# Gated feed-forward layers around a state-space mixer with convolution and pooling

A Trainium2 kernel in Tile, and a series of changes to it. Each change is traced through the code, then its result is given.

The kernel handles the tokens as two halves of 512 and 576 columns and passes them through a feed-forward layer, an input projection, a chunked state-space scan and a second feed-forward layer. fp32 operands are split into high and low `F32R` parts (`wh`/`wl`, `hi`/`lo`), and TensorE sums their products in PSUM; most layers use the seven block products of `PRODUCTS`. Python generators wrapped in `Chain` decide the order in which instructions are traced, stepped by `tick()` against the estimated TensorE time `pe[0]`. Tiles of one tag share a fixed number of slots, for example three each for `wh` and `wl`, six for `wraw`, and eight PSUM banks divided between `pd` and `ps`. Tracked reads and writes, those of `hold` among them, order the engines, while `tc.issue_after` and `tc.keep_in_program_order` add scheduling order at chosen points.

## The inputs

The reference program's inputs, by name, type and shape:

~~~text
x_prompt: float32 [1, 1024, 1024]
x_sample: float32 [8, 8, 1024]
state_pool: float32 [1, 8, 15, 1024]
state_conv: float32 [1, 8, 3, 3072]
state_ssm: float32 [1, 8, 32, 64, 128]
norm_ffn1: float32 [1, 1024]
ffn1_w_in: float32 [1, 1024, 5632]
ffn1_w_out: float32 [1, 2816, 1024]
norm_mix: float32 [1, 1024]
w_in: float32 [1, 1024, 8224]
pool_w_group: float32 [1, 4, 256, 256]
pool_scale: float32 [1, 1024]
pool_w_out: float32 [1, 1024, 1024]
conv_w: float32 [1, 4, 3072]
conv_b: float32 [1, 3072]
dt_bias: float32 [1, 32]
a_log: float32 [1, 32]
d_skip: float32 [1, 32]
ssd_norm: float32 [1, 2048]
ssd_w_out: float32 [1, 2048, 1024]
w_o: float32 [1, 1024, 1024]
norm_ffn2: float32 [1, 1024]
ffn2_w_in: float32 [1, 1024, 5632]
ffn2_w_out: float32 [1, 2816, 1024]
norm_final: float32 [1024]
~~~

## The kernel

This version passes the check below. Parts that the changes do not touch are left out, as marked.

~~~python
from contextlib import ExitStack
import concourse.bass as bass
import concourse.tile as tile
from concourse import mybir
from concourse.masks import make_identity
from concourse._compat import with_exitstack
F32 = mybir.dt.float32
F32R = mybir.dt.float32r
I32 = mybir.dt.int32
AF = mybir.ActivationFunctionType
ALU = mybir.AluOpType
P = 128
D = 1024
KD = D // P
FF = 2816
NFF = FF // P
SEQ = 1024
NB, NT = 8, 8
NS = NB * NT
EPS = 1e-6
HIST = 15
CH = 128
NH, NG, HPG, HD, DS = 32, 4, 8, 64, 128
CONVD = 3072
OFF_U, OFF_Z, OFF_X, OFF_B, OFF_C = 0, 1024, 3072, 5120, 5632
OFF_DT, OFF_G0, OFF_G1 = 6144, 6176, 7200
HALVES = (0, 1)
NTOK = (512, 576)
PIECES = (((0, 512),), ((0, 288), (288, 576)), ((0, 256),), ((256, 576),))
HALF_OF = (0, 1, 1, 1)
NPAIR = (256, 288)
N_ACT, N_PAIR, N_BIG, N_PD = 42, 8, 3, 4
N_RAW, N_W = 6, 3
N_FX, N_S, N_PDF = 17, 4, 6
N_PLAIN, N_APART = (3, 2), 1
N_GATE = (6, 4)
PRODUCTS = (("1", 0), ("2", 1), ("6", 0), ("5", 2), ("7", 0), ("3", 2), ("4", 0))
N_FP = 4
STEP = (5.0, 3.8)
STEP_S = 1.0
POST, RIPE = 1.0, 3.0
GP = (1.5, 1.2)
HN_AT, HN_PACE, HN_R = 3.0, 3.0, 2.0
MP = 2.0
R_WAIT0 = 3.5
R_WAIT = 0.5
F_Y = 0.5
X1_AT = 4.0
T_AT, T_PACE = 2.0, 1.5
TURN_AT, CONST_AT = 60.0, 40.0
HP, HP_ST, HP_EV, HP_SC = 40, 0, 60, 80
SETS = (((0,), (1,), (2,), (3,)), ((0, 1), (2,), (3,)))
PART_AT, PART_W, PART_PACE = 20.0, 6.0, 3.0
NKK, NQ, NA = NFF // 2, 272, 32
ORDER2 = "4251736"
# ... lines 56 to 60 left out
IN_PAIRS = "457"
RES2 = {2: (0, (4, 5, 6, 7)), 3: (0, (0, 1, 2, 3)), 4: (1, (0, 1, 2, 3)), 5: (1, (4, 5, 6, 7))}
X_AT, X_PACE, X_LAG, X_LAG_END = 2.0, 1.6, 6, 4
RES_PACE = 3.0
SUM_PACE = 1.5
# ... lines 66 to 75 left out
):
    nc = tc.nc
    V, S, T, G = nc.vector, nc.scalar, nc.tensor, nc.gpsimd
    dma = nc.sync.dma_start
    cp = ctx.enter_context(tc.tile_pool(name="const", bufs=1))
    sp = ctx.enter_context(tc.tile_pool(name="work", bufs=2))
    dp = ctx.enter_context(tc.tile_pool(name="dram", bufs=1, space=bass.MemoryType.DRAM))
    uid = [0]
    def nm(s):
        uid[0] += 1
        return f"{s}_{uid[0]}"
    def act(shape=(P, 576), dt=F32, name="a"):
        return sp.tile(list(shape), dt, tag="act", bufs=N_ACT, name=nm(name))
    def pair(n, name="hl"):
        t = sp.tile([P, 2, 576], F32R, tag="pair", bufs=N_PAIR, name=nm(name))
        return t[:, 0, :n], t[:, 1, :n], t
    stage = {}
    def open_stage(name, npd):
        st = ExitStack()
        stage["p"] = st.enter_context(tc.tile_pool(name=name, bufs=2))
        stage["ps"] = st.enter_context(tc.tile_pool(name=name + "_psum", bufs=8, space=bass.MemoryType.PSUM))
        stage["npd"], stage["name"] = npd, name
        return st
    def big(dt=F32, name="b"):
        return stage["p"].tile([P, 4, 576], dt, tag="big", bufs=N_BIG, name=nm(name))
    def small(shape, name="s", bufs=2, dt=F32, pool=None):
        return (pool or stage["p"]).tile(list(shape), dt, tag=name, bufs=bufs, name=nm(name))
    def fx(dt=F32, name="x"):
        if stage["name"] == "mix":
            return act((P, 576), dt, name)
        return stage["p"].tile([P, 592], dt, tag="fx", bufs=N_FX, name=nm(name))
    def psum(tag="ps", name="ps"):
        npd = stage["npd"]
        return stage["ps"].tile([P, 512], F32, tag=tag, bufs=npd if tag == "pd" else 8 - npd, name=nm(name))
    pe = [0.0]
    chains = []
    class Chain:
        def __init__(self, gen, delay):
            self.gen, self.due, self.done = gen, pe[0] + delay, False
        def step(self):
            try:
                self.due = pe[0] + (next(self.gen) or 0.0)
            except StopIteration:
                self.done = True
                chains.remove(self)
    def start(gen, delay=0.0):
        c = Chain(gen, delay)
        chains.append(c)
        return c
# ... lines 125 to 133 left out
    def finish(c):
        while not c.done:
            c.step()
    def tick():
        while chains:
            c = min(chains, key=lambda q: q.due)
            if c.due > pe[0]:
                return
            c.step()
    def mm(out, lhsT, rhs, start=True, stop=True, free=False):
        T.matmul(out, lhsT, rhs, start=start, stop=stop, skip_group_check=free)
        pe[0] += max(out.free_size(), 64) / 2400.0 * (1 if rhs.dtype == F32R else 4)
# ... lines 146 to 148 left out
    def const(shape, src, name):
        t = cp.tile(list(shape), F32, tag=name, name=name)
        nc.scalar.dma_start(t, src)
        return t
    ident = cp.tile([P, P], F32, tag="ident", name="ident")
    make_identity(nc, ident)
    ones = cp.tile([P, P], F32, tag="ones", name="ones")
    G.memset(ones, 1.0)
    mhalf = cp.tile([P, 8], F32, tag="mhalf", name="mhalf")
# ... lines 158 to 173 left out
    cols = cp.tile([P, nr], F32, tag="cols", name="cols")
    def load_cols(lo_, hi_):
        rt = act((P, P), name="rows")
        at = 0
        for src, n in rows:
            if lo_ <= at < hi_:
                (dma if lo_ else nc.scalar.dma_start)(rt[at - lo_ : at - lo_ + n, :], src.rearrange("(k p) -> k p", p=P))
            at += n
        yield 8
        pt = psum("ps", "prow")
        tr(pt[:, : hi_ - lo_], rt[: hi_ - lo_, :], ident[: hi_ - lo_, : hi_ - lo_])
        V.tensor_copy(cols[:, lo_:hi_], pt[:, : hi_ - lo_])
    tri = cp.tile([P, P], F32, tag="tri", name="tri")
    strict = cp.tile([P, P], F32, tag="strict", name="strict")
    tri_s = cp.tile([NS, NS], F32, tag="tri_s", name="tri_s")
    strict_s = cp.tile([NS, NS], F32, tag="strict_s", name="strict_s")
    bsel = cp.tile([NS, NB], F32, tag="bsel", name="bsel")
    bsel3 = cp.tile([96, 4], F32, tag="bsel3", name="bsel3")
    invcnt = cp.tile([P, 16], F32, tag="invcnt", name="invcnt")
    dtb = cp.tile([NH, 1], F32, tag="dtb", name="dtb")
    Abc = cp.tile([P, NH], F32, tag="Abc", name="Abc")
    Dcol = cp.tile([P, 16], F32, tag="Dcol", name="Dcol")
    hp = [0]
    late = []
    def load_consts():
        yield from load_cols(nr0, nr1)
        yield from load_cols(nr1, nr)
        for t, src in ((tri, c_tri), (strict, c_strict), (tri_s, c_tri_s), (strict_s, c_strict_s), (bsel, c_bsel),
                       (invcnt, c_invcnt.partition_broadcast(P)), (dtb, dt_bias[0].rearrange("(h o) -> h o", o=1)),
                       (Abc, a_log[0].partition_broadcast(P))):
            hold(t, late[1][:1, 0, :1])
            dma(t, src)
        dsk = d_skip[0].rearrange("(q h) -> h q", h=2)
# ... lines 207 to 215 left out
    xspill = [[dp.tile([P, NTOK[h]], F32, tag=f"xs{h}_{m}", name=f"xspill{h}_{m}") for m in range(KD)] for h in HALVES]
    accd = [[dp.tile([P, NTOK[h]], F32, tag=f"ac{h}_{m}", name=f"accd{h}_{m}") for m in range(KD)] for h in HALVES]
    acs_d = [dp.tile([4, NH, CH], F32, tag=f"acsd{h}", name=f"acsd{h}") for h in HALVES]
    eac_d = [dp.tile([4, NH, CH], F32, tag=f"eacd{h}", name=f"eacd{h}") for h in HALVES]
    acs_sd = dp.tile([NH, NS], F32, tag="acssd", name="acssd")
    cd_sd = dp.tile([NH, NB], F32, tag="cdsd", name="cdsd")
    dtd_sd = dp.tile([NS, NH], F32, tag="dtdsd", name="dtdsd")
    def spill(name, n):
        return [[dp.tile([P, NTOK[h]], F32, tag=f"{name}{h}_{k}", name=f"{name}{h}_{k}") for k in range(n)] for h in HALVES]
    convd, zd, gd, dhd, dld = (spill(*a) for a in (("cv", 24), ("zd", 16), ("gd", 16), ("dh", KD), ("dl", KD)))
    xnd = [dp.tile([P, NTOK[0]], F32, tag=f"xn{k}", name=f"xnd{k}") for k in range(KD)]
    dtp = [dp.tile([P, 576], F32, tag=f"dtp{h}", name=f"dtp{h}") for h in HALVES]
    ahead = {}
    def hold(t, src):
        G.tensor_copy(t[:1, :1], src)
    def load_w(w, k0, nk, c0, ncol=P, behind=None, keep=False, pin=lambda i: i):
        if (k0, c0) in ahead:
            return ahead.pop((k0, c0))
        if (w.tensor.name, k0, c0) in parted:
            nth[0] += 1
            out = []
            for t, src in zip(("wh", "wl"), parted[w.tensor.name, k0, c0]):
                if nth[0] % 2:
                    o = sp.tile([P, 4 * P], F32, tag="wraw", bufs=N_RAW, name=nm(t)).bitcast(F32R)
                else:
                    o = sp.tile([P, 4 * P], F32R, tag=t, bufs=N_W, name=nm(t))
                o = o[:, : nk * P]
                dma(o.bitcast(F32), src)
                out.append(o.rearrange("p (k c) -> p k c", c=ncol))
            return tuple(out)
        raw, wh, wl = (sp.tile([P, 4 * P], d, tag=t, bufs=n, name=nm(t))[:, : nk * ncol]
                       for t, d, n in (("wraw", F32, N_RAW), ("wh", F32R, N_W), ("wl", F32R, N_W)))
        if behind is not None:
            hold(raw, behind)
        dma(raw.rearrange("p (k c) -> p k c", c=ncol),
            w[k0 * P : (k0 + nk) * P, c0 : c0 + ncol].rearrange("(k p) c -> p k c", p=P))
        with tc.high_priority(hp[0]):
            pin(S.activation(wh, raw, AF.Copy))
            pin(V.tensor_tensor(wl, raw, wh.bitcast(F32), op=ALU.subtract))
        if keep:
            to = [dp.tile([P, nk * P], F32, tag=nm("part"), name=nm("part")) for _ in range(2)]
            for a, b in zip(to, (wh, wl)):
                dma(a, b.bitcast(F32))
            parted[w.tensor.name, k0, c0] = to
        return wh.rearrange("p (k c) -> p k c", c=ncol), wl.rearrange("p (k c) -> p k c", c=ncol)
    parted, nth = {}, [0]
    def part(w, chunks, wait=PART_W, pace=PART_PACE):
        for k0, nk, c0 in chunks:
            t = fx(name="pr")[:, : nk * P]
            dma(t.rearrange("p (k c) -> p k c", c=P),
                w[k0 * P : (k0 + nk) * P, c0 : c0 + P].rearrange("(k p) c -> p k c", p=P))
            yield wait
            a = fx(F32R, "ph")[:, : nk * P]
            split(t, a, t.bitcast(F32R))
            yield 2.0
            to = [dp.tile([P, nk * P], F32, tag=nm("part"), name=nm("part")) for _ in range(2)]
            dma(to[0], a.bitcast(F32))
            dma(to[1], t)
            parted[w.tensor.name, k0, c0] = to
            yield max(pace - 2.0, 0.5)
    def products(out, Wh, Wl, kk, cs, xs, k, nk):
        for ps_, (W, lo_) in enumerate(((Wh, False), (Wh, True), (Wl, False))):
            for (h, fh, fl), pts in zip(xs, out):
                X = (fl if lo_ else fh)[k]
# ... lines 280 to 282 left out
    def banks(xs, tag, name):
        return [[psum(tag, name) for _ in PIECES[x[0]]] for x in xs]
    def dense(w, rk0, nk, c0, xs, tag="pd", name="pd", keep=False):
        out = banks(xs, tag, name)
        for kb in range(0, nk, 4):
# ... lines 288 to 292 left out
        return out
    def dense2(w, rk0, c0, xs, tags=("pd", "pd"), name="pd"):
        wh, wl = load_w(w, rk0, 2, c0, 2 * P)
        for j in range(2):
# ... lines 297 to 300 left out
            tick()
    def split(src, hi, lo, scale=1.0):
        S.activation(hi, src, AF.Identity, scale=scale)
        if isinstance(scale, float) and scale == 1.0:
            V.tensor_tensor(lo, src, hi.bitcast(F32), op=ALU.subtract)
        else:
            V.scalar_tensor_tensor(lo, src, scale, hi.bitcast(F32), op0=ALU.mult, op1=ALU.subtract)
    def rsqrt(r, ss):
        G.tensor_tensor(r, ss, mhalf[: ss.shape[0], : ss.shape[1]], op=ALU.pow)
    def along(out, r, i, n=P):
        tr(out, r[:n, i : i + 1].broadcast_to([n, P]), ident[:n, :n])
    def rstd(tiles, h, count, out, pace=1.0):
        N = NTOK[h]
# ... lines 314 to 348 left out
        yield 1.5
    def scaled(out, pts, h, r):
        for pt, (a, b) in zip(pts, PIECES[h]):
            V.tensor_tensor(out[:, a:b], pt[:, : b - a], r[:, a:b], op=ALU.mult)
    def func(out, pts, h, f, scale=1.0):
        for pt, (a, b) in zip(pts, PIECES[h]):
            S.activation(out[:, a:b], pt[:, : b - a], f, scale=scale)
    def wino_weights(w, ka, kb, nk, ca, cb, raws=None):
# ... lines 357 to 359 left out
        def add(a, b, op, name):
            t = stage["p"].tile([P, 4 * P], F32, tag="wsum", bufs=N_S, name=nm(name))[:, : nk * P]
# ... lines 362 to 364 left out
        def parts(a):
            wh, wl = (sp.tile([P, 4 * P], F32R, tag=t, bufs=N_W, name=nm(t))[:, : nk * P] for t in ("wh", "wl"))
# ... lines 367 to 381 left out
    def wino_raw(w, ka, kb, nk, ca, cb):
        out = []
        for k0, c0 in ((ka, ca), (kb, ca), (ka, cb), (kb, cb)):
            raw = sp.tile([P, 4 * P], F32, tag="wraw", bufs=N_RAW, name=nm("wraw"))[:, : nk * P]
            dma(raw.rearrange("p (k c) -> p k c", c=P), w[k0 * P : (k0 + nk) * P, c0 : c0 + P].rearrange("(k p) c -> p k c", p=P))
            out.append(raw)
        return out
    def wino(weights, nk, xs, after, beside=True):
        banks = [[None] * 3 for _ in xs]
        for (p, b), (wh, wl) in zip(PRODUCTS, weights):
            for i, (h, X) in enumerate(xs):
# ... lines 393 to 397 left out
                if h == 0 and beside:
                    both = banks[i][b].rearrange("p (a b) -> p a b", a=2)
                    for k in range(nk):
                        x = X[p][k]
                        mm(both, wh[:, k, :], x, start=new and k == 0, stop=False, free=True)
                        mm(out, wl[:, k, :], x[:, 0, :], start=False, stop=k == nk - 1, free=True)
                    after(p, i, banks[i])
                    tick()
                    continue
                for k in range(nk):
                    xh, xl = X[p][k] if h else (X[p][k][:, 0, :], X[p][k][:, 1, :])
                    for j, (W, x) in enumerate(((wh, xh), (wh, xl), (wl, xh))):
                        mm(out, W[:, k, :], x, start=new and k == 0 and j == 0, stop=k == nk - 1 and j == 2, free=True)
                after(p, i, banks[i])
                tick()
    def combine(h, xn, hi, lo, hl, X, pace, gate=None):
        n = NPAIR[h]
        f, s_ = slice(0, n), slice(n, 2 * n)
        for p, i0, cs in (("1", 0, f), ("2", 4, f), ("3", 4, s_)):
            X[p] = [(hi[i0 + i][:, cs], lo[i0 + i][:, cs]) if h else hl[i0 + i][:, :, cs] for i in range(4)]
        for p in "6574":
            X[p] = []
        if gate is not None:
            gate = G.tensor_copy(gate, lo[3][:1, :1].bitcast(F32)).ins
        def sub(out, a, b):
            if gate is None:
                G.tensor_tensor(out, a, b, op=ALU.subtract)
                return
            with tc.issue_after(gate):
                G.tensor_tensor(out, a, b, op=ALU.subtract)
        def put(src, p, a=None, b=None):
            both = None
            if a is None:
                t = act((P, 576), F32R, "X")
                a, b = t[:, f], t[:, s_]
                both = t[:, : 2 * n].rearrange("p (a b) -> p a b", a=2)
            S.activation(a, src, AF.Copy)
            V.tensor_tensor(b, src, a.bitcast(F32), op=ALU.subtract)
            X[p].append((a, b) if h else both)
        for i in range(4):
            a, b = xn[i], xn[4 + i]
            sub(a[:, s_], a[:, s_], a[:, f])
            t2 = fx(name="t2")[:, f]
            sub(t2, b[:, s_], a[:, s_])
            put(t2, "6")
            put(a[:, s_], "5")
            yield pace
            sub(a[:, f], t2, a[:, f])
            sub(b[:, f], b[:, f], t2)
            put(a[:, f], "7")
            yield pace
        yield None
        for i in range(4):
            put(xn[4 + i][:, f], "4", hi[i][:, s_], lo[i][:, s_])
            if h == 0:
                X["4"][i] = hl[i][:, :, s_]
            yield pace
    def ffn_in(wi, ff, xs):
        out = {}
        def after0(p, i, bk):
            A, B, C = bk
# ... lines 459 to 491 left out
        def after(p, i, bk):
            h = xs[i][0]
            if h == 0:
                return after0(p, i, bk)
            n = NPAIR[h]
            A, B, C = (b[:, :n] if b is not None else None for b in bk)
            if p == "1":
                t = fx(name="t")
                out[i] = o = {"g": fx(name="g"), "t1": t[:, :n], "t5": t[:, :n], "t2": t[:, n : 2 * n]}
                S.copy(o["t1"], A)
                return
            o = out[i]
            g1, g2 = o["g"][:, :n], o["g"][:, n : 2 * n]
            if p == "2":
                V.tensor_tensor(g1, B, o["t1"], op=ALU.add)
                S.activation(g1, g1, AF.Silu)
            elif p == "6":
                S.copy(o["t2"], A)
            elif p == "5":
                S.copy(o["t5"], C)
            elif p == "7":
                V.tensor_tensor(o["t5"], A, o["t5"], op=ALU.add)
            elif p == "3":
                V.tensor_tensor(g2, C, o["t2"], op=ALU.add)
                S.activation(g2, g2, AF.Silu)
            else:
                V.tensor_tensor(g1, g1, A, op=ALU.mult)
                G.tensor_tensor(g2, g2, o["t5"], op=ALU.mult)
                produced(ff, h, o["g"])
        wino(wino_weights(wi, 0, 4, 4, ff * P, FF + ff * P), 4, xs, after)
    def ffn_in_plain(wi, ff, x):
        h = x[0]
        g = fx(name="g")
        pg, pu = banks([x], "pd", "pg")[0], banks([x], "pd", "pu")[0]
        for kb in (0, 4):
            ws = [load_w(wi, kb, 4, c0 + ff * P) for c0 in (0, FF)]
            for kk in range(4):
                for pts, (wh, wl) in zip((pg, pu), ws):
                    products([pts], wh, wl, kk, slice(0, P), [x], kb + kk, KD)
                    tick()
        func(g, pg, h, AF.Silu)
        for pt, (a, b) in zip(pu, PIECES[h]):
            V.tensor_tensor(g[:, a:b], g[:, a:b], pt[:, : b - a], op=ALU.mult)
        dma(hdram[h][ff], g[:, : NTOK[h]])
        produced(ff, h, g, True)
    made, summing = {}, []
    def produced(ff, h, g, spilled=False):
        made[ff, h] = None if spilled else g
        kk, odd = divmod(ff, 2)
# ... lines 541 to 549 left out
    def sums(kk):
# ... lines 551 to 562 left out
        def both(p, out, x0, x1, y, op):
            G.tensor_tensor(out[:, a], x0[:, a], y[:, b0], op=op)
            G.tensor_tensor(out[:, s], x1[:, :NA], y[:, b1], op=op)
            late_.append((xq[p][kk], out[:, :n]))
        def keep():
            while len(late_) > 1:
                dma(*late_.pop(0))
# ... lines 570 to 580 left out
        yield SUM_PACE
        keep()
        G.tensor_tensor(e1[:, NA : NA + n], e1[:, NA : NA + n], o1[:, NA : NA + n], op=ALU.subtract)
        late_.append((xq["3"][kk], e1[:, NA : NA + n]))
        yield SUM_PACE
        keep()
        yield SUM_PACE
        dma(*late_.pop(0))
    def operands(prep, plain, gate=None):
        X, behind = [{}, {}], []
        for h in HALVES:
            finish(prep[h][0])
            x = prep[h][1][0]
            gen = combine(h, x[3], x[1], x[2], x[4], X[h], T_PACE, None if h else gate)
            def first(gen):
                for p in gen:
                    if p is None:
                        return
                    yield p
            c = start(first(gen), T_AT)
            plain(x[:3])
            behind.append(start(rest(c, gen)))
        for c in behind:
            finish(c)
        return X
    def ffn(wi, wo, prep, after, half=None, side=None, gate=None):
        def plain(x):
            for ff in range(N_PLAIN[x[0]]):
                ffn_in_plain(wi, ff, x)
        X = operands(prep, plain, gate)
        if side:
            side = start(side, PART_AT)
        for ff in range(N_PLAIN[1], N_PLAIN[0]):
            ffn_in(wi, ff, [(1, X[1])])
        for ff in range(N_PLAIN[0], NFF - N_APART):
            ffn_in(wi, ff, [(h, X[h]) for h in HALVES])
        for h in HALVES:
            for ff in range(NFF - N_APART, NFF):
                ffn_in(wi, ff, [(h, X[h])])
        if side:
            finish(side)
        second(wo, after, half)
    def second_weights(wo, p, kp, n2, m0):
        raws = []
        for x, y in BLOCKS2[p]:
            raw = sp.tile([P, 4 * P], F32, tag="wraw", bufs=N_RAW, name=nm("wraw"))[:, : n2 * 2 * P]
# ... lines 627 to 630 left out
        with tc.high_priority(hp[0]):
            if len(raws) > 1:
                s = stage["p"].tile([P, 4 * P], F32, tag="wsum", bufs=N_S, name=nm("ws"))[:, : n2 * 2 * P]
# ... lines 634 to 637 left out
            if len(raws) > 1 or nth[0] % 5 < 3:
                wh, wl = (sp.tile([P, 4 * P], F32R, tag=t, bufs=N_W, name=nm(t))[:, : n2 * 2 * P] for t in ("wh", "wl"))
            else:
                wh, wl = (stage["p"].tile([P, 4 * P], F32R, tag="wsum", bufs=N_S, name=nm(t))[:, : n2 * 2 * P] for t in ("wh", "wl"))
            S.activation(wh, s, AF.Copy)
            V.tensor_tensor(wl, s, wh.bitcast(F32), op=ALU.subtract)
        return [t.rearrange("p (k c) -> p k c", c=2 * P) for t in (wh, wl)]
    def second(wo, after, half):
        X, C, touched = {p: [] for p in ORDER2}, {}, set()
        n = 2 * NQ
        def fetch_x(p, kks, pace, lag=X_LAG):
            loaded = []
            def part_x(t, a):
# ... lines 651 to 667 left out
        def residual(h, ms):
            loaded = []
            for m in ms + (None,):
# ... lines 671 to 680 left out
                yield RES_PACE
        def add(pt, m, side, c, sign):
            if side:
                to = [(1, NA + NQ * c, 0, NQ)]
# ... lines 685 to 739 left out
        after(1, [C[m, 1] for m in range(KD)])
    def rest(c, gen):
        finish(c)
        yield from gen
    xq = {p: [dp.tile([P, 2 * NQ], F32, tag=f"xq{p}_{k}", name=f"xq{p}_{k}") for k in range(NKK)] for p in ORDER2}
    hdram = [[dp.tile([P, NTOK[h]], F32, tag=f"hd{h}_{k}", name=f"hd{h}_{k}") for k in range(NFF)] for h in HALVES]
# ... lines 746 to 750 left out
    def load_x(h, out):
        N = NTOK[h]
# ... lines 753 to 758 left out
        for src, _, c in blocks:
            raws.append([])
            for q in range(2):
                t = act((P, 512), name="xin")
                if h == 1:
                    hold(t, late[0][:1, 0, :1])
                dma(t[:c, :], src[:, q * 512 : (q + 1) * 512])
                raws[-1].append(t)
        late.append(ss)
        yield X1_AT if h else 0.2
        if h == 0:
            pts = [psum("pd" if k < 6 else "ps", "ptx") for k in range(KD)]
            for i in range(4):
                cut = slice(i, i + 1)
                for q in range(2):
                    junk = act((P, 512), name="junk")
                    S.activation(junk, raws[i][q], AF.Square, accum_out=ss[:, q, cut])
                V.tensor_tensor(ss[:, 2, cut], ss[:, 0, cut], ss[:, 1, cut], op=ALU.add)
                V.tensor_scalar(ss[:, 2, cut], ss[:, 2, cut], 1.0 / D, EPS, op0=ALU.mult, op1=ALU.add)
                rsqrt(ss[:, 3, cut], ss[:, 2, cut])
                dg = act((P, P), name="dg")
                V.tensor_scalar_mul(dg, ident, ss[:, 3, cut])
                for k in range(KD):
                    mm(pts[k][:, i * P : (i + 1) * P], raws[i][k // 4][:, (k % 4) * P : (k % 4 + 1) * P], dg)
                yield 0.5
            yield from leave_x(h, out, pts, None)
            return
        for i, (_, c0, c) in enumerate(blocks):
            for q in range(2):
                junk = act((P, 512), name="junk")
                S.activation(junk[:c], raws[i][q][:c], AF.Square, accum_out=ss[:c, q, i : i + 1])
            yield 0.5
        v = ss[:, 0, :nb]
        V.tensor_tensor(v, v, ss[:, 1, :nb], op=ALU.add)
        V.tensor_scalar(v, v, 1.0 / D, EPS, op0=ALU.mult, op1=ALU.add)
        rsqrt(ss[:, 2, :nb], v)
        yield 0.5
        dg = act((P, 576), name="dg")
        dg = [dg[:, i * P : i * P + b[2]] for i, b in enumerate(blocks)]
        for i, (_, c0, c) in enumerate(blocks):
            V.tensor_scalar_mul(dg[i][:c, :c], ident[:c, :c], ss[:c, 2, i : i + 1])
        pq = psum("ps", "pxs")
        for k in range(KD):
            mm(pq[:, k * NS : (k + 1) * NS], raws[4][k // 4][:NS, (k % 4) * P : (k % 4 + 1) * P], dg[4][:NS, :NS])
        def turned(k):
            pt = psum("ps", "ptx")
            for i in range(4):
                mm(pt[:, i * P : (i + 1) * P], raws[i][k // 4][:, (k % 4) * P : (k % 4 + 1) * P], dg[i])
            return pt
        yield from leave_x(h, out, turned, pq)
    def leave_x(h, out, pts, pq):
        N = NTOK[h]
        hi, lo, xn, hl = [None] * KD, [None] * KD, [None] * KD, [None] * KD
        for k in range(KD):
            pt = pts(k) if h else pts[k]
            x = fx(name="xn") if k >= 4 else act((P, 576), name="xn")
            a, b, both = (act((P, 576), F32R, "hi"), act((P, 576), F32R, "lo"), None) if h else pair(576)
            g = cols[:, i_g1 + k : i_g1 + k + 1]
            S.activation(x[:, :512], pt, AF.Copy, scale=g)
            if h == 0 and k % 2:
                S.activation(a[:, :512], pt, AF.Copy, scale=g)
            else:
                V.tensor_scalar_mul(a[:, :512], pt, g)
            if h == 1:
                ps_ = pq[:, k * NS : (k + 1) * NS]
                S.activation(x[:, 512:N], ps_, AF.Copy, scale=g)
                V.tensor_scalar_mul(a[:, 512:N], ps_, g)
            (G if k % 2 and h else V).tensor_tensor(b[:, :N], x[:, :N], a[:, :N].bitcast(F32), op=ALU.subtract)
            hi[k], lo[k], xn[k], hl[k] = a, b, x, both
            yield 0.9
        out.append((h, hi, lo, xn, hl))
    def turn_x(h):
        for q in range(2):
# ... lines 832 to 844 left out
    def norm_parts(xt, h, gi, out, pace=1.0, away=None, pace_r=None):
        N = NTOK[h]
        rr = []
        yield from rstd([t[:, :N] for t in xt], h, D, rr, pace_r or pace)
        hi, lo, xn, hl = [], [], [], []
        for k in range(KD):
            x = fx(name="xn") if k >= 4 and not away else act((P, 576), name="xn")
            a, b, both = (act((P, 576), F32R, "hi"), act((P, 576), F32R, "lo"), None) if h else pair(576)
            V.scalar_tensor_tensor(x[:, :N], xt[k][:, :N], cols[:, gi + k : gi + k + 1], rr[0], op0=ALU.mult, op1=ALU.mult)
            split(x[:, :N], a[:, :N], b[:, :N])
            hi.append(a)
            lo.append(b)
            xn.append(x)
            hl.append(both)
            yield pace
            if away:
                dma(away[k], x[:, :N])
        out.append((h, hi, lo, xn, hl))
    wi1 = ffn1_w_in[0]
    prep1m = [None, None]
    def after1(h, xt):
        o = []
        if h == 0:
            prep1m[0] = start(norm_parts(xt, 0, i_gm, o, HN_PACE, xnd, HN_R), HN_AT), o
        def away():
            for m in range(KD):
                dma(xspill[h][m], xt[m][:, : NTOK[h]])
                yield 2.0
        start(away(), 5.0)
        if h == 1:
            finish(prep1m[0][0])
            _, hi, lo, _, hl = prep1m[0][1][0]
            xn = [fx(name="xn") if k >= 4 else act((P, 576), name="xn") for k in range(KD)]
            for k in (0, 4, 1, 5, 2, 6, 3, 7):
                dma(xn[k][:, : NTOK[0]], xnd[k])
            prep1m[0][1][0] = (0, hi, lo, xn, hl)
            prep1m[1] = start(norm_parts(xt, 1, i_gm, o, 1.2), 0.5), o
    def mix_dt(h, xs):
        N = NTOK[h]
# ... lines 884 to 889 left out
        def chain():
# ... lines 891 to 924 left out
            mm(pa[:, 0:128], tri, dA[:, :128])
            mm(pa[:, 128:256], strict, dA[:, :128])
            mm(pa[:, 256:384], ones, dA[:, :128])
            mm(pa[:, 384:512], dA[:, :128], tri)
            afm = t2[:, 320:448]
            V.tensor_copy(acs[:, :128], pa[:, 0:128])
            S.activation(dtd, pa[:, 128:256], AF.Exp)
            S.activation(cd, pa[:, 256:384], AF.Exp)
            V.tensor_copy(afm, pa[:, 384:512])
            dma(acs_d[h].rearrange("c h l -> (c h) l"), afm)
            eafm = t1[:, :128]
            S.activation(eafm, afm, AF.Exp)
            dma(eac_d[h].rearrange("c h l -> (c h) l"), eafm)
            V.tensor_tensor(dtd, dtd, dt[:, :128], op=ALU.mult)
            if h == 1:
                ps_ = psum("ps", "pacss")
                ds_ = dA[:NS, 128:160]
                mm(ps_[:NS, 0:32], tri_s, ds_)
                mm(ps_[:NS, 32:64], strict_s, ds_)
                mm(ps_[:NH, 64:128], ds_, tri_s)
                mm(ps_[:NH, 128:136], ds_, bsel)
                V.tensor_copy(acs[:NS, 128:160], ps_[:NS, 0:32])
                S.activation(q[:NS, 128:160], ps_[:NS, 32:64], AF.Exp)
                V.tensor_tensor(q[:NS, 128:160], q[:NS, 128:160], dt[:NS, 128:160], op=ALU.mult)
# ... lines 949 to 956 left out
    uhist = cp.tile([P, KD, HIST], F32, tag="uhist", name="uhist")
    chist = cp.tile([P, 24, 3], F32, tag="chist", name="chist")
    W = w_in[0]
    BASE = {"c": OFF_X, "u": OFF_U, "z": OFF_Z, "g": OFF_G0}
    BEFORE = {"c": 3, "u": HIST, "z": 0, "g": 0}
    work, hists, poster, hurry = [], {}, [None], [False]
    def post(gen):
        work.append((pe[0] + RIPE, gen))
    def post_gate(h, i, x):
# ... lines 966 to 972 left out
    def post_conv(h, ct, raw, new):
        N = NTOK[h]
# ... lines 975 to 995 left out
    def post_u(h, k, raw, smp):
        N = NTOK[h]
# ... lines 998 to 1041 left out
    def done(kind, i, h, raw):
        H, N = BEFORE[kind], NTOK[h]
# ... lines 1044 to 1072 left out
        def put():
            key = kind, (ct0(i) if kind == "c" else i // 2)
            if key not in outs:
                outs[key] = fx(name="so"), []
            t, got = outs[key]
            at = i // 20 if i >= 16 else i % 2
            pt = psum("ps", "pst8")
            tr(pt[:n, :P], rows_, ident)
            S.copy(t[:n, at * P : at * P + P], pt[:n, :P])
            got.append(i)
            yield POST
            if len(got) < 2:
                return
            segs = ((0, P, 16 + i % 4), (P, P, 20 + i % 4)) if i >= 16 else ((0, 2 * P, i // 2 * 2),)
            new_p, new_s, last_ = (new_pool_p, new_pool_s, NT) if kind == "u" else (new_conv_p, new_conv_s, 3)
            for c0, nc_, t0 in segs:
                cs, cd_ = slice(c0, c0 + nc_), slice(t0 * P, t0 * P + nc_)
                dma(new_p[0, 0, :, cd_], t[: n - 64, cs])
                for b in range(NB):
                    r1 = n - 64 + (b + 1) * NT
                    dma(new_s[0, b, (7 if kind == "u" else 0) :, cd_], t[r1 - last_ : r1, cs])
        post(put())
    def proj_pair(kind, ia, ib, xs):
# ... lines 1096 to 1104 left out
            def turn():
                for q, i in enumerate((ia, ib)):
                    smp = fx(name="urs")[:, :552].rearrange("p (q b r) -> p q b r", q=3, b=NB)
                    smp = [smp[:, q_] for q_ in range(3)]
                    pt = psum("ps", "puh")
                    tr(pt[:, :120], t[:120, q * P : (q + 1) * P], ident[:120, :120])
                    S.copy(smp[0][:, :, :HIST], pt[:, :120].rearrange("p (b r) -> p b r", r=HIST))
                    hists["u", i] = smp
            later(6.0, turn)
        def after(p, i, bk):
            h = xs[i][0]
            n = NPAIR[h]
            f, s_ = slice(0, n), slice(n, 2 * n)
            if p == "1":
                new = act if len(xs) == 1 else fx
                out[i] = {"a": new(name="ra"), "b": new(name="rb")}
            o = out[i]
            a, b = o["a"], o["b"]
            af, as_, bf, bs = a[:, H : H + n], a[:, H + n : H + 2 * n], b[:, H : H + n], b[:, H + n : H + 2 * n]
            A, B, C = bk
            with tc.high_priority(HP):
                leave(p, h, n, o, af, as_, bf, bs, A, B, C)
            if p == "3":
                done(kind, ia, h, a)
            elif p == "4":
                done(kind, ib, h, b)
        def leave(p, h, n, o, af, as_, bf, bs, *bk):
            A, B, C = (x[:, :n] if x is not None else None for x in bk)
# ... lines 1133 to 1147 left out
    def in_proj(prep):
        dts = []
        def plain(x):
            h = x[0]
            dts.append(mix_dt(h, [x]))
            for i in range(N_GATE[h]):
                pg = dense(W, 0, KD, OFF_G0 + i * P, [x], name="pg0")[0]
                t = fx(name="t0")
                func(t, pg, h, AF.Tanh, 0.5)
                dma(gd[h][i], t[:, : NTOK[h]])
        X = operands(prep, plain)
        both = [(h, X[h]) for h in HALVES]
        last = [False]
        def worker():
            while work or not last[0]:
                if work and (last[0] or hurry[0] or work[0][0] <= pe[0]):
                    yield from work.pop(0)[1]
                else:
                    yield 1.0
        c = poster[0] = start(worker())
        post(sample_hist())
        split_so = start(part(ssd_w_out[0], so_chunks, 5.0, 5.0), 2.0)
        for i in range(N_GATE[0], 16, 2):
            proj_pair("g", i, i + 1, both)
        for g in range(NG):
            for kind, ia, ib in (("c", 16 + g, 20 + g), ("c", 4 * g, 4 * g + 1), ("c", 4 * g + 2, 4 * g + 3),
                                 ("u", 2 * g, 2 * g + 1), ("z", 4 * g, 4 * g + 1), ("z", 4 * g + 2, 4 * g + 3)):
                proj_pair(kind, ia, ib, both)
        ahead_d = [{}, {}]
        for h, k in ((0, 0), (0, 1), (1, 0), (1, 1), (0, 2), (0, 3)):
            ahead_d[h][k] = load_d(h, k)
        for i in range(N_GATE[1], N_GATE[0], 2):
            proj_pair("g", i, i + 1, both[1:])
        last[0] = True
        for c_ in dts + [split_so, c]:
            finish(c_)
        dma(new_pool_s[0, :, 0:7, :], state_pool[0, :, 8:HIST, :])
        return ahead_d
# ... lines 1186 to 1192 left out
    st = open_stage("ffn1", N_PDF)
    finish(start(load_cols(0, nr0)))
    prep1 = [(start(load_x(h, o)), o) for h, o in ((0, []), (1, []))]
    prep1[0][0].step()
    first_w = load_w(wi1, 0, 4, 0)
    for _ in range(4):
        prep1[0][0].step()
    ahead[0, 0] = first_w
    for kb in (0, 4):
        for c0 in (FF,) if kb == 0 else (0, FF):
            ahead[kb, c0] = load_w(wi1, kb, 4, c0, behind=late[0][:1, 0, :1] if kb else None,
                                pin=tc.keep_in_program_order)
    prep1[1][0].step()
    def turn():
        for h in HALVES:
            yield from turn_x(h)
    start(turn(), TURN_AT)
    start(load_consts(), CONST_AT)
    hp[0] = HP
    so_chunks = [(g * 4, 4, m * P) for g in range(NG) for m in range(KD)]
    def side():
        yield from part(ffn2_w_in[0], [(kb, 4, c0 + ff * P) for ff in range(N_PLAIN[0]) for kb in (0, 4) for c0 in (0, FF)])
        yield from part(w_o[0], [(kb, 4, m * P) for m in range(KD) for kb in (0, 4)])
    ffn(wi1, ffn1_w_out[0], prep1, after1, side=side(), gate=late[0][:1, 3, 4:5])
    ahead_d = in_proj(prep1m)
    st.close()
    st = open_stage("mix", N_PD)
# ... lines 1220 to 1228 left out
    def pool_branch():
# ... lines 1230 to 1256 left out
        for m in range(KD):
# ... lines 1258 to 1268 left out
            for h in HALVES:
# ... lines 1270 to 1272 left out
                dma(accd[h][m], ts[h])
    def spread(Bf, xs4):
        out = []
        for i in range(2):
# ... lines 1277 to 1299 left out
    def ssd_a(h, g, c, Bf, Cf, xs4, dts, h0s):
        dt, acs, dtd, cd, cdp = dts
        smp = c == 4
        L = NS if smp else CH
# ... lines 1304 to 1366 left out
    UNITS = [(pr, bh) for bh in range(2) for pr in range(4)]
    def load_state(g, u):
# ... lines 1369 to 1371 left out
        return t
    def ssd_b(h, g, c, a, hold, Cf, y4, dts, h0s):
        dt, acs, dtd, cd, cdp = dts
        abs_, xp, xd, ea, btok, L, tok = a
# ... lines 1376 to 1382 left out
            def turn(h0):
                pt = psum("ps", "ph0T")
                for b in range(4):
                    tr(pt[:, b * P : (b + 1) * P], h0[:, b, :], ident)
                hT = act((P, 4, P), name="h0T")
                S.copy(hT.rearrange("p b n -> p (b n)"), pt)
                return hT
# ... lines 1390 to 1432 left out
        else:
# ... lines 1434 to 1436 left out
            G.tensor_tensor(ysl, ysl, ea, op=ALU.add)
    def ssd_st(h, g, c, a, dts):
        cd = dts[3]
        btok, xd = a[4], a[2]
# ... lines 1441 to 1446 left out
        hn_ = act((P, 512), name="hst")
        with tc.high_priority(HP_ST):
            if hold is None:
                S.copy(hn_, pst)
            else:
                G.tensor_tensor(hn_.rearrange("p (h d) -> p h d", d=HD), hold.rearrange("p (h d) -> p h d", d=HD),
                                cd[:, hc : hc + HPG].unsqueeze(2).broadcast_to([P, HPG, HD]), op=ALU.mult)
                V.tensor_tensor(hn_, hn_, pst, op=ALU.add)
        hstate[g] = hn_
        return hold
    def ssd_group(h, g, Bf, Cf, xs4, dts, zs):
        y4 = xs4
        prev, h0s = None, {}
        step = STEP[h]
        for c in range(4 + h):
            ga = ssd_a(h, g, c, Bf, Cf, xs4, dts, h0s)
            next(ga)
            if c == 3:
                for j in range(4):
                    z = act((P, NTOK[h]), name="z")
                    dma(z, zd[h][g * 4 + j])
                    zs.append(z)
            yield step
            if prev:
                prev += (ssd_st(h, g, *prev, dts),)
            a = yield from ga
            yield step
            if prev:
                yield from ssd_b(h, g, *prev, Cf, y4, dts, h0s)
            prev = (c, a)
        yield step
        yield from ssd_b(h, g, *prev, ssd_st(h, g, *prev, dts), Cf, y4, dts, h0s)
        if h == 1:
            pt = psum("ps", "pfin")
            for j in range(4):
                tr(pt[:, j * P : (j + 1) * P], hstate[g][:, j * P : (j + 1) * P], ident)
            fo = act((P, 512), name="fin")
            S.copy(fo, pt)
            dma(new_ssm_p[0, 0, g * HPG : (g + 1) * HPG].rearrange("(q h) p n -> (h p) q n", h=2),
                fo.rearrange("p (q n) -> p q n", n=P))
    def gating(h, g, y4, zs, out):
        N = NTOK[h]
# ... lines 1489 to 1506 left out
    def fetch(h, g):
        N = NTOK[h]
        Bf, Cf = (small((P, 576), "bc", 4)[:, :N] for _ in range(2))
        xs4 = big(name="xs4")
        dma(Bf, convd[h][16 + g])
        dma(Cf, convd[h][20 + g])
        for j in range(4):
            dma(xs4[:, j, :N], convd[h][4 * g + j])
        return Bf, Cf, xs4
# ... lines 1516 to 1530 left out
    def scan():
        todo = [(h, g) for h in HALVES for g in range(NG)]
        dts = [fetch_dts(0)]
        cur = fetch(*todo[0])
        for i, (h, g) in enumerate(todo):
            if (h, g) == (0, 1):
                dts.append(fetch_dts(1))
            nxt = fetch(*todo[i + 1]) if i + 1 < len(todo) else None
            yn, zs = [], []
            yield from ssd_group(h, g, *cur, dts[h], zs)
            gated[h, g] = start(gating(h, g, cur[2], zs, yn), GP[1]), yn
            cur = nxt
    cs = start(scan())
    cs.step()
    def scanned(h, g):
        while (h, g) not in gated:
            cs.step()
        finish(gated[h, g][0])
        return gated[h, g][1][0]
# ... lines 1550 to 1565 left out
    def merge(h, gs, acc):
        N = NTOK[h]
# ... lines 1568 to 1595 left out
    def out_proj(h, mh, ml):
        N = NTOK[h]
# ... lines 1598 to 1638 left out
    parts = (prompt[:4], prompt[4:] + [sample])
    def turn_out(g, q, i, tag="ps"):
        h, _, c0, n = parts[g][i]
        pt = psum(tag, "ptf")
# ... lines 1643 to 1685 left out
    xf = []
    def half2(g, xt):
        finish(fin[-1])
        xf.append(xt)
        fin.append(start(final_head(g)))
    def after2(g, xt):
        if g == 0:
            def whole():
# ... lines 1694 to 1704 left out
_INS = ['x_prompt', 'x_sample', 'state_pool', 'state_conv', 'state_ssm', 'norm_ffn1', 'ffn1_w_in',
# ... lines 1706 to 1708 left out
_OUTS = [((1, 1024, 1024), 'float32'), ((8, 8, 1024), 'float32'), ((1, 1, 15, 1024), 'float32'),
# ... lines 1710 to 1723 left out
def kernel(**inputs):
# ... lines 1725 to 1732 left out
    for name, a in named:
        arrays[f"in_{name}_dram"] = a
        args.append(nc.dram_tensor(f"in_{name}_dram", a.shape, _mybir.dt.from_np(a.dtype), kind="ExternalInput").ap())
    for i, (shape, dtype) in enumerate(_OUTS):
        dt = _mybir.dt.from_np(_np.dtype(dtype))
        args.append(nc.dram_tensor(f"out_{i}_dram", shape, dt, kind="ExternalOutput").ap())
# ... lines 1739 to 1743 left out
~~~

## The check

Each version is built for the chip and then run in the instruction-level simulator with its race detector on. The run must end, and the outputs must be finite and agree with the reference within bounds. A version can fail by a data race (a PSUM bank conflict among them), a semaphore race, a deadlock, NaN or inf, wrong values, a read of memory that it has not written, or a refusal by the build. The simulator fills memory that was never written with NaN and refuses most reads of bytes that still belong to an earlier tile. Tile gives a tile its slot at its first write; tiles of one tag take their slots in the order in which the code first writes them, while other ready work may be reordered; a deadlock over slots is found when the kernel is built.

## Change 1, to the kernel above

~~~diff
--- before.py
+++ after.py
@@ -194,7 +194,7 @@
     Abc = cp.tile([P, NH], F32, tag="Abc", name="Abc")
     Dcol = cp.tile([P, 16], F32, tag="Dcol", name="Dcol")
     hp = [0]
-    late = []
+    late, pinned = [], []
     def load_consts():
         yield from load_cols(nr0, nr1)
         yield from load_cols(nr1, nr)
@@ -808,17 +808,24 @@
         yield from leave_x(h, out, turned, pq)
     def leave_x(h, out, pts, pq):
         N = NTOK[h]
+        def pin_w4(ins):
+            for w in pinned:
+                if w.ins.engine == ins.ins.engine:
+                    tc.add_manual_dep(ins.ins, w.ins.name, mybir.DependencyInfo(
+                        mybir.DependencyClass.NoSync, mybir.DependencyReason.DATA), reason="keep_in_program_order")
+            return ins
         hi, lo, xn, hl = [None] * KD, [None] * KD, [None] * KD, [None] * KD
         for k in range(KD):
             pt = pts(k) if h else pts[k]
             x = fx(name="xn") if k >= 4 else act((P, 576), name="xn")
             a, b, both = (act((P, 576), F32R, "hi"), act((P, 576), F32R, "lo"), None) if h else pair(576)
             g = cols[:, i_g1 + k : i_g1 + k + 1]
-            S.activation(x[:, :512], pt, AF.Copy, scale=g)
+            pin = (lambda i: i) if h or k != 4 else pin_w4
+            pin(S.activation(x[:, :512], pt, AF.Copy, scale=g))
             if h == 0 and k % 2:
                 S.activation(a[:, :512], pt, AF.Copy, scale=g)
             else:
-                V.tensor_scalar_mul(a[:, :512], pt, g)
+                pin(V.tensor_scalar_mul(a[:, :512], pt, g))
             if h == 1:
                 ps_ = pq[:, k * NS : (k + 1) * NS]
                 S.activation(x[:, 512:N], ps_, AF.Copy, scale=g)
@@ -1201,7 +1208,7 @@
     for kb in (0, 4):
         for c0 in (FF,) if kb == 0 else (0, FF):
             ahead[kb, c0] = load_w(wi1, kb, 4, c0, behind=late[0][:1, 0, :1] if kb else None,
-                                pin=tc.keep_in_program_order)
+                                pin=lambda i: pinned.append(tc.keep_in_program_order(i)))
     prep1[1][0].step()
     def turn():
         for h in HALVES:
~~~

The change records the pinned weight splits in `pinned` and makes half 0's `k == 4` evictions in `leave_x` follow those on the same engine. Two things are to be checked: whether the `wh` and `wl` slots needed by the fourth split come free without those evictions, and whether every instruction in `pinned` is traced before `pin_w4` adds its edges.

`load_w` draws `wh` and `wl` from tags of `N_W` = 3 slots, and four splits are traced before half 0 is evicted: `first_w`, then (0, FF), (4, 0) and (4, FF). At `kb` = 0 `ffn_in_plain` reads the first two in 24 products over `kk` 0 to 3, which use only `hi[0..3]` and `lo[0..3]`. Those come from `k` = 0 to 3 of `leave_x`, where `pin` is the identity. The same evictions free four of the six `pd` banks, and `pg` and `pu` need two. So slots return for the fourth split while `k == 4` still waits. `k` = 5 to 7 queue behind it in the `pair` and `fx` tags, and nothing at `kb` = 0 reads them.

`pinned` is filled by three `load_w` calls of the set-up loop: three instructions on S and three on V. Set-up steps half 0 only to its fourth `yield 0.5`. `leave_x` is reached when `operands` runs `finish(prep[h][0])`, inside the later `ffn` call. Every edge therefore ties a later-traced eviction to an earlier-traced split of its engine, and, since the fourth split's slots come free without those evictions, no circle forms.

Verdict: it passes the check.

Result: the version passed the check.

## Change 2, to the kernel above

~~~diff
--- before.py
+++ after.py
@@ -410,21 +410,15 @@
                         mm(out, W[:, k, :], x, start=new and k == 0 and j == 0, stop=k == nk - 1 and j == 2, free=True)
                 after(p, i, banks[i])
                 tick()
-    def combine(h, xn, hi, lo, hl, X, pace, gate=None):
+    def combine(h, xn, hi, lo, hl, X, pace):
         n = NPAIR[h]
         f, s_ = slice(0, n), slice(n, 2 * n)
         for p, i0, cs in (("1", 0, f), ("2", 4, f), ("3", 4, s_)):
             X[p] = [(hi[i0 + i][:, cs], lo[i0 + i][:, cs]) if h else hl[i0 + i][:, :, cs] for i in range(4)]
         for p in "6574":
             X[p] = []
-        if gate is not None:
-            gate = G.tensor_copy(gate, lo[3][:1, :1].bitcast(F32)).ins
         def sub(out, a, b):
-            if gate is None:
-                G.tensor_tensor(out, a, b, op=ALU.subtract)
-                return
-            with tc.issue_after(gate):
-                G.tensor_tensor(out, a, b, op=ALU.subtract)
+            G.tensor_tensor(out, a, b, op=ALU.subtract)
         def put(src, p, a=None, b=None):
             both = None
             if a is None:
@@ -586,12 +580,12 @@
         keep()
         yield SUM_PACE
         dma(*late_.pop(0))
-    def operands(prep, plain, gate=None):
+    def operands(prep, plain):
         X, behind = [{}, {}], []
         for h in HALVES:
             finish(prep[h][0])
             x = prep[h][1][0]
-            gen = combine(h, x[3], x[1], x[2], x[4], X[h], T_PACE, None if h else gate)
+            gen = combine(h, x[3], x[1], x[2], x[4], X[h], T_PACE)
             def first(gen):
                 for p in gen:
                     if p is None:
@@ -603,11 +597,11 @@
         for c in behind:
             finish(c)
         return X
-    def ffn(wi, wo, prep, after, half=None, side=None, gate=None):
+    def ffn(wi, wo, prep, after, half=None, side=None):
         def plain(x):
             for ff in range(N_PLAIN[x[0]]):
                 ffn_in_plain(wi, ff, x)
-        X = operands(prep, plain, gate)
+        X = operands(prep, plain)
         if side:
             side = start(side, PART_AT)
         for ff in range(N_PLAIN[1], N_PLAIN[0]):
@@ -766,23 +760,6 @@
                 raws[-1].append(t)
         late.append(ss)
         yield X1_AT if h else 0.2
-        if h == 0:
-            pts = [psum("pd" if k < 6 else "ps", "ptx") for k in range(KD)]
-            for i in range(4):
-                cut = slice(i, i + 1)
-                for q in range(2):
-                    junk = act((P, 512), name="junk")
-                    S.activation(junk, raws[i][q], AF.Square, accum_out=ss[:, q, cut])
-                V.tensor_tensor(ss[:, 2, cut], ss[:, 0, cut], ss[:, 1, cut], op=ALU.add)
-                V.tensor_scalar(ss[:, 2, cut], ss[:, 2, cut], 1.0 / D, EPS, op0=ALU.mult, op1=ALU.add)
-                rsqrt(ss[:, 3, cut], ss[:, 2, cut])
-                dg = act((P, P), name="dg")
-                V.tensor_scalar_mul(dg, ident, ss[:, 3, cut])
-                for k in range(KD):
-                    mm(pts[k][:, i * P : (i + 1) * P], raws[i][k // 4][:, (k % 4) * P : (k % 4 + 1) * P], dg)
-                yield 0.5
-            yield from leave_x(h, out, pts, None)
-            return
         for i, (_, c0, c) in enumerate(blocks):
             for q in range(2):
                 junk = act((P, 512), name="junk")
@@ -797,20 +774,15 @@
         dg = [dg[:, i * P : i * P + b[2]] for i, b in enumerate(blocks)]
         for i, (_, c0, c) in enumerate(blocks):
             V.tensor_scalar_mul(dg[i][:c, :c], ident[:c, :c], ss[:c, 2, i : i + 1])
-        pq = psum("ps", "pxs")
+        if h == 1:
+            pq = psum("ps", "pxs")
+            for k in range(KD):
+                mm(pq[:, k * NS : (k + 1) * NS], raws[4][k // 4][:NS, (k % 4) * P : (k % 4 + 1) * P], dg[4][:NS, :NS])
+        hi, lo, xn, hl = [None] * KD, [None] * KD, [None] * KD, [None] * KD
         for k in range(KD):
-            mm(pq[:, k * NS : (k + 1) * NS], raws[4][k // 4][:NS, (k % 4) * P : (k % 4 + 1) * P], dg[4][:NS, :NS])
-        def turned(k):
             pt = psum("ps", "ptx")
             for i in range(4):
                 mm(pt[:, i * P : (i + 1) * P], raws[i][k // 4][:, (k % 4) * P : (k % 4 + 1) * P], dg[i])
-            return pt
-        yield from leave_x(h, out, turned, pq)
-    def leave_x(h, out, pts, pq):
-        N = NTOK[h]
-        hi, lo, xn, hl = [None] * KD, [None] * KD, [None] * KD, [None] * KD
-        for k in range(KD):
-            pt = pts(k) if h else pts[k]
             x = fx(name="xn") if k >= 4 else act((P, 576), name="xn")
             a, b, both = (act((P, 576), F32R, "hi"), act((P, 576), F32R, "lo"), None) if h else pair(576)
             g = cols[:, i_g1 + k : i_g1 + k + 1]
@@ -1213,7 +1185,7 @@
     def side():
         yield from part(ffn2_w_in[0], [(kb, 4, c0 + ff * P) for ff in range(N_PLAIN[0]) for kb in (0, 4) for c0 in (0, FF)])
         yield from part(w_o[0], [(kb, 4, m * P) for m in range(KD) for kb in (0, 4)])
-    ffn(wi1, ffn1_w_out[0], prep1, after1, side=side(), gate=late[0][:1, 3, 4:5])
+    ffn(wi1, ffn1_w_out[0], prep1, after1, side=side())
     ahead_d = in_proj(prep1m)
     st.close()
     st = open_stage("mix", N_PD)
~~~

The change sends half 0 through the general path of `load_x`, folds `leave_x` into it and drops the `gate` ordering in `combine`. Two things are to be checked: whether the pinned fourth weight split can get its `wh` and `wl` slots with half 0's evictions traced after it, and whether half 0 touches only written parts of `ss`, `dg` and `raws`.

Set-up traces `first_w` and three pinned splits before half 0's evictions, with three `wh` and three `wl` slots. The pins order the splits among themselves; half 0's evictions carry none. Its path uses `act`, `pair` and `fx` tiles and two `ps` banks, each bank returned by the two evictions of its `k`, and `pg` and `pu` find the six `pd` banks unused. So `hi[0..3]` and `lo[0..3]` appear, the `kb` = 0 products read the first two split pairs, and two slots return for the fourth. The in-place write of `v` follows the `hold` reads of `late[0]`, which, besides the squares traced before them, need only free slots: four of six `wraw`, and `act` with 42.

`NTOK[0]` = 512 is four blocks of 128. The squares write `ss[:c, q, i : i + 1]` for both `q`, the `nb` columns are one per block, and each `dg[i][:c, :c]` is written whole. The turning matmuls read `raws[i]` and `dg[i]` for `i` = 0 to 3. Block 4, `pq` and the columns from 512 on stand under `if h == 1:`. Dropping `gate` removes only an order on G; the subtractions keep their data dependences.

Verdict: it passes the check.

Result: the version passed the check.

## Change 3, on top of change 1

~~~diff
--- before.py
+++ after.py
@@ -820,7 +820,7 @@
             x = fx(name="xn") if k >= 4 else act((P, 576), name="xn")
             a, b, both = (act((P, 576), F32R, "hi"), act((P, 576), F32R, "lo"), None) if h else pair(576)
             g = cols[:, i_g1 + k : i_g1 + k + 1]
-            pin = (lambda i: i) if h or k != 4 else pin_w4
+            pin = (lambda i: i) if h or k else tc.keep_in_program_order
             pin(S.activation(x[:, :512], pt, AF.Copy, scale=g))
             if h == 0 and k % 2:
                 S.activation(a[:, :512], pt, AF.Copy, scale=g)
~~~

The change replaces `pin_w4` on half 0's `k == 4` evictions with `tc.keep_in_program_order` on its `k == 0` evictions. Two things are to be checked: whether the `wh` and `wl` slots awaited by the pinned fourth split come free without the `k == 0` evictions, and whether the unpinned `k == 4` evictions still release their `pts` banks to later `psum` tiles.

Four splits are traced before half 0's evictions, and tag `wh` has three slots, held by `first_w`, (0, FF) and (4, 0). The fourth, (4, FF), waits for one at `pin(S.activation(wh, raw, AF.Copy))`. The first two are released by the `kb` = 0 products, which read `hi[0]` and `lo[0]`; (4, 0) is read only afterwards, at `kb` = 4. `hi[0]` is written by the `k == 0` `V.tensor_scalar_mul`, and `lo[0]` also needs `x` from the `k == 0` `S.activation`. Both are now kept in traced order with the splits: on S behind the fourth `wh`, on V behind the fourth `wl`, which itself reads that `wh`. The circle is closed: split, slot, `kb` = 0 products, `hi[0]`, `k == 0` eviction, split.

`pts[4]` is a `pd` bank read by two `k == 4` evictions without an edge to a split. Its `a`, however, is the fifth tile of tag `pair`, and tiles of a tag are first written in traced order, so it stands behind the blocked `a` of `k == 0`. The same holds for every later `k`. No `pd` bank returns, `pg` cannot be placed either, and the build stops with nothing able to issue.

Verdict: it deadlocks.

Result: the version deadlocked.

~~~text
DeadlockException: Deadlock detected!
Tile wh_42_523 (needed by I-527, InstActivation from kernel.py::253) is waiting for a slot of tag 'wh' of pool 'work' (bufs=3); all of that tag's slots are held by wh_13_428, wh_36_510, wh_39_516.
Tile wraw_155_942 (needed by I-945, InstDMACopy from kernel.py::250) is waiting for a slot of tag 'wraw' of pool 'work' (bufs=6); all of that tag's slots are held by wraw_124_814, wraw_127_820, wraw_143_894, wraw_146_900, wraw_152_936, wraw_41_522.
If the tiles on a line above must be live at the same time, raise bufs= for their tag or give some of them another tag.
  line 1746, in kernel: with _tile.TileContext(nc) as tc:
~~~
